# A change to a kernel

A Trainium2 kernel in Tile. Each change is traced through the code before it is run; then its result is given, and at the end why.

## The inputs

From the reference program:

~~~python
D_MODEL = 1024
BATCH = 1
SEQ = 512
DEPTH = 1
CHUNK = 64
RWKV_HEAD_DIM = 64
RWKV_WIDTH = D_MODEL
RWKV_HEADS = RWKV_WIDTH // RWKV_HEAD_DIM
CONV_WIDTH = D_MODEL
CONV_KERNEL = 31
DECAY_LORA = D_MODEL // 16
A_LORA = D_MODEL // 16
V_LORA = D_MODEL // 32
G_LORA = D_MODEL // 8
D_FF = -(-8 * D_MODEL // (3 * 256)) * 256
N_IN_COLS = 3 * RWKV_WIDTH + 2 * CONV_WIDTH + 2 * D_MODEL
RMS_EPS = 1e-6
LN_EPS = 1e-5
GN_EPS = 64e-5
kernel_name = 'rwkv7_conformer_gated_hybrid'
_drawn_inputs = setup_inputs
def setup_inputs(seed: int = 0) -> dict:
    key = jax.random.key(seed)
    ks = iter(jax.random.split(key, 48))
    def nrm(shape, scale):
        return jax.random.normal(next(ks), shape, jnp.float32) * scale
    def unif(shape, lo, hi):
        return jax.random.uniform(next(ks), shape, jnp.float32, lo, hi)
    L, D, RW, CW = DEPTH, D_MODEL, RWKV_WIDTH, CONV_WIDTH
    Lv = DEPTH - 1
    return {
        'x': nrm((BATCH, SEQ, D), 1.0),
        'pre_mix_norm': 1.0 + nrm((L, D), 0.05),
        'post_mix_norm': 1.0 + nrm((L, D), 0.05),
        'pre_ffn_norm': 1.0 + nrm((L, D), 0.05),
        'post_ffn_norm': 1.0 + nrm((L, D), 0.05),
        'w_in': nrm((L, D, N_IN_COLS), D ** -0.5),
        'mu_rkv': unif((L, 3, RW), 0.0, 1.0),
        'mu_wag': unif((L, 3, D), 0.0, 1.0),
        'decay_w0': unif((L, RW), -6.0, -1.0),
        'decay_w1': nrm((L, D, DECAY_LORA), D ** -0.5),
        'decay_w2': nrm((L, DECAY_LORA, RW), 0.5 * DECAY_LORA ** -0.5),
        'a_0': nrm((L, RW), 0.5),
        'a_1': nrm((L, D, A_LORA), D ** -0.5),
        'a_2': nrm((L, A_LORA, RW), 0.5 * A_LORA ** -0.5),
        'g_1': nrm((L, D, G_LORA), D ** -0.5),
        'g_2': nrm((L, G_LORA, RW), G_LORA ** -0.5),
        'vres_mu': unif((Lv, D), 0.0, 1.0),
        'vres_0': nrm((Lv, RW), 0.5),
        'vres_1': nrm((Lv, D, V_LORA), D ** -0.5),
        'vres_2': nrm((Lv, V_LORA, RW), 0.5 * V_LORA ** -0.5),
        'k_k': 0.85 + nrm((L, RW), 0.05),
        'k_a': 1.0 + nrm((L, RW), 0.05),
        'r_k': nrm((L, RWKV_HEADS, RWKV_HEAD_DIM), 0.1),
        'gn_w': 1.0 + nrm((L, RW), 0.05),
        'gn_b': nrm((L, RW), 0.01),
        'w_rwkv_out': nrm((L, RW, D), RW ** -0.5),
        'conv_dw': nrm((L, CONV_KERNEL, CW), CONV_KERNEL ** -0.5),
        'conv_b': nrm((L, CW), 0.01),
        'conv_ln_w': 1.0 + nrm((L, CW), 0.05),
        'conv_ln_b': nrm((L, CW), 0.01),
        'w_conv_out': nrm((L, CW, D), CW ** -0.5),
        'w_out': nrm((L, D, D), D ** -0.5),
        'ffn_w_gate': nrm((L, D, D_FF), D ** -0.5),
        'ffn_w_up': nrm((L, D, D_FF), D ** -0.5),
        'ffn_w_down': nrm((L, D_FF, D), D_FF ** -0.5),
    }
def setup_inputs(seed=0):
    import zlib
    import numpy as np
    out = dict(_drawn_inputs(seed))
    spreads = {}
    factors = {'decay_w1': 4.447, 'decay_w2': 4.448, 'gn_b': 8.0, 'conv_b': 4.913, 'conv_ln_b': 8.0}
    for name, (base, spread) in spreads.items():
        noise = np.random.default_rng([zlib.crc32(name.encode()), seed]).standard_normal(out[name].shape)
        drawn = base * np.exp(spread * noise) if base else spread * noise
        out[name] = __import__('jax').numpy.asarray(drawn.astype(out[name].dtype))
    for name, factor in factors.items():
        out[name] = (out[name] * factor).astype(out[name].dtype)
    return out
~~~

## The kernel

This version passes the check below.

~~~python
import math
from contextlib import ExitStack
import concourse.bass as bass
import concourse.tile as tile
from concourse import mybir
from concourse._compat import with_exitstack
F32 = mybir.dt.float32
F32R = mybir.dt.float32r
AF = mybir.ActivationFunctionType
ALU = mybir.AluOpType
AX = mybir.AxisListType
PSUM = bass.MemoryType.PSUM
P = 128
T = 512
D = 1024
NT = D // P
L = 64
NCH = T // L
HD = 64
B32 = 32
FF = 2816
NF = FF // P
KW = 31
WK = 4
PERIOD = 52.0
NCL = 4
CPERIOD = 96.0
CPERIOD2 = 24.0
CONV0 = 70.0
DTC = 0.6
PIN = False
POST = 42.0
LEAD = 8.0
DTF = 0.9
SOLVE = 14.0
CH0 = 0.0
CHP = 6.2
CHS = 1.4
C0 = math.exp(-0.5)
RMS_EPS = 1e-6
LN_EPS = 1e-5
GN_EPS = 64e-5
VECS = ["pre_mix_norm", "post_mix_norm", "pre_ffn_norm", "post_ffn_norm",
        "mu_r", "mu_k", "mu_v", "mu_w", "mu_a", "mu_g",
        "decay_w0", "a_0", "k_k", "k_a", "r_k", "gn_w", "gn_b",
        "conv_b", "conv_ln_w", "conv_ln_b"]
NV = len(VECS)
C_ID, C_CEN, C_BO = 0, 128, 256
C_STR, C_INC = 384, 448
C_SEL, C_SELV, C_ONE = 512, 514, 516
C_EYE, C_RST = 520, 776
NC = 776 + T
def _constants():
    import numpy as np
    c = np.zeros((P, NC), np.float32)
    p = np.arange(P)
    same = (p[:, None] // HD == p[None, :] // HD).astype(np.float32)
    c[:, C_ID:C_ID + P] = np.eye(P)
    c[:, C_CEN:C_CEN + P] = np.eye(P) - same / HD
    c[:, C_BO:C_BO + P] = same
    t = np.arange(L)
    c[:, C_STR:C_STR + L] = (p[:, None] % L) < t[None]
    c[:, C_INC:C_INC + L] = (p[:, None] % L) <= t[None]
    c[:, C_SEL:C_SEL + 2] = p[:, None] // HD == np.arange(2)[None]
    c[:, C_SELV:C_SELV + 2] = c[:, C_SEL:C_SEL + 2] / HD
    c[:, C_ONE] = 1.0 / D
    cls = (p // 8) % 4
    i, q = np.meshgrid(np.arange(B32), np.arange(8), indexing="ij")
    c[:, C_EYE:C_EYE + 256] = (i.reshape(1, -1) == 4 * q.reshape(1, -1) + cls[:, None])
    c[:, C_RST:C_RST + T] = (np.arange(T) % L != 0)[None]
    return c
@with_exitstack
def tile_hybrid_block(ctx, tc, xT, cst, prm, dwp, wl1, w2g, w_in, w_ro, w_co, w_o,
                      w_gt, w_up, w_dn, outT, dbg=None):
    nc = tc.nc
    V, G, S = nc.vector, nc.gpsimd, nc.scalar
    pinned = [False]
    class PE:
        @staticmethod
        def matmul(*a, **k):
            i = nc.tensor.matmul(*a, **k)
            return tc.keep_in_program_order(i) if pinned[0] else i
        @staticmethod
        def transpose(*a, **k):
            i = nc.tensor.transpose(*a, **k)
            return tc.keep_in_program_order(i) if pinned[0] else i
    def order(later, earlier):
        tc.add_manual_dep(later.ins, earlier.ins.name,
                          mybir.DependencyInfo(mybir.DependencyClass.NoSync,
                                               mybir.DependencyReason.DATA),
                          reason="psum accumulation order")
    cp = ctx.enter_context(tc.tile_pool(name="cp", bufs=1))
    wp = ctx.enter_context(tc.tile_pool(name="wp", bufs=3))
    tp = ctx.enter_context(tc.tile_pool(name="tp", bufs=1))
    sp = ctx.enter_context(tc.tile_pool(name="sp", bufs=2))
    pd = ctx.enter_context(tc.tile_pool(name="pd", bufs=2, space=PSUM))
    pm = ctx.enter_context(tc.tile_pool(name="pm", bufs=2, space=PSUM))
    pc = ctx.enter_context(tc.tile_pool(name="pc", bufs=1, space=PSUM))
    py = ctx.enter_context(tc.tile_pool(name="py", bufs=1, space=PSUM))
    def tmp(name, tag=None, bufs=1, cols=T):
        return tp.tile([P, cols], F32, tag=tag or name, bufs=bufs, name=name)
    def f(ap):
        return ap.bitcast(F32)
    cs = cp.tile([P, NC], F32, name="cs")
    pr = cp.tile([P, NV * NT], F32, name="pr")
    dw = cp.tile([P, NT * KW], F32, name="dw")
    drv = cp.tile([P, 7 * NT], F32, name="drv")
    ident = cs[:, C_ID:C_ID + P]
    cen = cs[:, C_CEN:C_CEN + P]
    bones = cs[:, C_BO:C_BO + P]
    m_str = cs[:, C_STR:C_STR + L]
    m_inc = cs[:, C_INC:C_INC + L]
    sel2 = cs[:, C_SEL:C_SEL + 2]
    sel2v = cs[:, C_SELV:C_SELV + 2]
    ones = cs[:, C_ONE:C_ONE + 1]
    eyeP = cs[:, C_EYE:C_EYE + 256]
    reset = cs[:, C_RST:C_RST + T]
    def vec(name, ct, lo=0, hi=P):
        j = VECS.index(name) * NT + ct
        return pr[lo:hi, j:j + 1]
    def vecs(name, n=1):
        j = VECS.index(name) * NT
        return pr[:, j:j + n * NT]
    D_OMR, D_OMK, D_OMV, D_W0H, D_A0H, D_KAH, D_KAO = range(7)
    def der(d, ct):
        return drv[:, d * NT + ct:d * NT + ct + 1]
    def split(src, hi, lo, eng=None):
        S.activation(out=hi, in_=src, func=AF.Copy)
        (eng or V).tensor_sub(lo, src, f(hi))
    def wload(wap, nk, eng=None):
        wf = wp.tile([P, nk * P], F32, tag="wf", name="wf")
        wh = wp.tile([P, nk * P], F32R, tag="wh", name="wh")
        wl = wp.tile([P, nk * P], F32R, tag="wl", name="wl")
        nc.sync.dma_start(out=wf, in_=wap)
        split(wf, wh, wl, eng)
        return wh, wl
    def acc3(ps, wh, wl, ks, rh, rl, first, last):
        n = len(ks)
        for j, k in enumerate(ks):
            a, b = wh[:, j * P:(j + 1) * P], wl[:, j * P:(j + 1) * P]
            PE.matmul(ps, lhsT=a, rhs=rh(k), start=first and j == 0, stop=False)
            PE.matmul(ps, lhsT=a, rhs=rl(k), start=False, stop=False)
            PE.matmul(ps, lhsT=b, rhs=rh(k), start=False, stop=last and j == n - 1)
    def dense(wap, rh, rl, eng=None, name="dn"):
        ps = pd.tile([P, T], F32, tag="dn", name=name)
        nk = wap.shape[1] // P
        for k0 in range(0, nk, WK):
            n = min(WK, nk - k0)
            wh, wl = wload(wap[:, k0 * P:(k0 + n) * P], n, eng)
            acc3(ps, wh, wl, range(k0, k0 + n), rh, rl, k0 == 0, k0 + n == nk)
        return ps
    def colstat(dst, src, rhs):
        for b in range(4):
            PE.matmul(dst(b), lhsT=src[:, b * P:(b + 1) * P], rhs=rhs, start=True, stop=True)
    def bcast(ps, lhs):
        for b in range(4):
            PE.matmul(ps[:, b * P:(b + 1) * P], lhsT=lhs(b), rhs=ident, start=True, stop=True)
    def bcast2(ps, r8, rx):
        S.activation(out=rx.rearrange("p (a v) -> p a v", v=HD),
                     in_=r8.unsqueeze(2).to_broadcast([P, 8, HD]), func=AF.Copy)
        bcast(ps, lambda b: rx[:, b * P:(b + 1) * P])
    def rstd_from(red, eps, n):
        a = sp.tile([P, n], F32, tag="st", bufs=6, name="ve")
        V.tensor_scalar_add(a, red, eps)
        b = sp.tile([P, n], F32, tag="st", bufs=6, name="sd")
        S.activation(out=b, in_=a, func=AF.Sqrt)
        r = sp.tile([P, n], F32, tag="st", bufs=6, name="rs")
        V.reciprocal(r, b)
        return r
    def all_rstd(ps_all, eps):
        red = sp.tile([P, 4], F32, tag="st", bufs=6, name="red")
        V.tensor_reduce(out=red, in_=ps_all, axis=AX.X, op=ALU.add)
        r = rstd_from(red, eps, 4)
        bc = pm.tile([P, T], F32, tag="sm", name="bc")
        bcast(bc, lambda b: r[:, b:b + 1].to_broadcast([P, P]))
        return bc
    ctx_h = ExitStack()
    hp = ctx_h.enter_context(tc.tile_pool(name="hp", bufs=1))
    HH = hp.tile([P, NT, T + 2], F32R, name="HH")
    HL = hp.tile([P, NT, T + 2], F32R, name="HL")
    hh = lambda k: HH[:, k, 2:T + 2]
    hl = lambda k: HL[:, k, 2:T + 2]
    hhs = lambda k: HH[:, k, 1:T + 1]
    hls = lambda k: HL[:, k, 1:T + 1]
    LH = hp.tile([P, T], F32R, name="LH")
    LL = hp.tile([P, T], F32R, name="LL")
    GH = hp.tile([P, T], F32R, name="GH")
    GL = hp.tile([P, T], F32R, name="GL")
    ctx_e = ExitStack()
    ep_ = ctx_e.enter_context(tc.tile_pool(name="early", bufs=1))
    xs = ep_.tile([P, NT, T], F32, name="xs")
    wa = ep_.tile([P, NT, 256], F32, name="wa")
    wb = ep_.tile([P, NT, 256], F32, name="wb")
    AH = ep_.tile([P, NT, 256], F32R, name="AH")
    AL = ep_.tile([P, NT, 256], F32R, name="AL")
    BH = ep_.tile([P, NT, 256], F32R, name="BH")
    BL = ep_.tile([P, NT, 256], F32R, name="BL")
    for k in range(NT):
        nc.sync.dma_start(out=xs[:, k, :], in_=xT[k * P:(k + 1) * P, :])
    nc.scalar.dma_start(out=cs, in_=cst)
    nc.scalar.dma_start(out=pr, in_=prm)
    nc.scalar.dma_start(out=wa, in_=wl1)
    nc.scalar.dma_start(out=dw, in_=dwp)
    for t_ in (HH, HL):
        G.memset(f(t_[:, :, 0:2]), 0.0)
    psx = pm.tile([P, 4, NT], F32, tag="sm", name="psx")
    for k in range(NT):
        sq = tmp("sq", bufs=2)
        S.activation(out=sq, in_=xs[:, k, :], func=AF.Square)
        colstat(lambda b: psx[:, b, k:k + 1], sq, ones)
    bcx = all_rstd(psx, RMS_EPS)
    for k in range(NT):
        V.scalar_tensor_tensor(out=xs[:, k, :], in0=xs[:, k, :], scalar=vec("pre_mix_norm", k),
                               in1=bcx, op0=ALU.mult, op1=ALU.mult)
        split(xs[:, k, :], hh(k), hl(k))
    V.tensor_scalar(out=drv[:, 0:3 * NT], in0=vecs("mu_r", 3), scalar1=-1.0, scalar2=1.0,
                    op0=ALU.mult, op1=ALU.add)
    V.tensor_scalar_mul(drv[:, 3 * NT:5 * NT], vecs("decay_w0", 2), 0.5)
    V.tensor_scalar_mul(drv[:, 5 * NT:6 * NT], vecs("k_a"), 0.5)
    V.tensor_scalar(out=drv[:, 6 * NT:7 * NT], in0=vecs("k_a"), scalar1=-0.5, scalar2=1.0,
                    op0=ALU.mult, op1=ALU.add)
    V.tensor_scalar_mul(dw, dw, 0.5)
    for (lo, hi, nm) in ((0, 64, "mu_w"), (64, 128, "mu_a"), (128, 256, "mu_g")):
        mu = vecs(nm).unsqueeze(2).to_broadcast([P, NT, hi - lo])
        V.tensor_mul(wb[:, :, lo:hi], wa[:, :, lo:hi], mu)
    V.tensor_sub(wa, wa, wb)
    split(wa, AH, AL)
    split(wb, BH, BL)
    for (lo, XH, XL) in ((0, LH, LL), (128, GH, GL)):
        ps = pd.tile([P, T], F32, tag="dn", name="lora")
        seq = []
        for k in range(NT):
            for (wh, wl, rh, rl) in ((AH, AL, hh, hl), (BH, BL, hhs, hls)):
                a, b = wh[:, k, lo:lo + P], wl[:, k, lo:lo + P]
                seq += [(a, rh(k)), (a, rl(k)), (b, rh(k))]
        for j, (w_, x_) in enumerate(seq):
            PE.matmul(ps, lhsT=w_, rhs=x_, start=j == 0, stop=j == len(seq) - 1)
        lo_f = tmp("lo_f", "ys")
        if lo == 0:
            S.activation(out=lo_f[0:64], in_=ps[0:64], func=AF.Tanh)
            S.activation(out=lo_f[64:128], in_=ps[64:128], func=AF.Copy)
        else:
            S.activation(out=lo_f, in_=ps, func=AF.Tanh, scale=0.5)
            S.activation(out=lo_f, in_=lo_f, func=AF.Identity, scale=0.5, bias=0.5)
        split(lo_f, XH, XL)
    ctx_e.close()
    ya = hp.tile([P, NT, T], F32, tag="ya", name="ya")
    ca = hp.tile([P, NT, T], F32, tag="ca", name="ca")
    cpad = []
    for j in range(2):
        t_ = hp.tile([P, KW - 1 + T], F32, tag=f"cpad{j}", bufs=1, name=f"cpad{j}")
        G.memset(t_[:, 0:KW - 1], 0.0)
        cpad.append(t_)
    ctx_w = ExitStack()
    kp = ctx_w.enter_context(tc.tile_pool(name="kp", bufs=2))
    Pbd = []
    for j in range(2):
        t_ = kp.tile([P, NCH, P], F32, tag=f"Pbd{j}", bufs=1, name=f"Pbd{j}")
        G.memset(t_, 0.0)
        Pbd.append(t_)
    Sbd = []
    for j in range(2):
        t_ = kp.tile([P, P], F32, tag=f"Sbd{j}", bufs=1, name=f"Sbd{j}")
        G.memset(t_, 0.0)
        Sbd.append(t_)
    def ktmp(name, bufs=1, cols=T):
        return kp.tile([P, cols], F32, tag=name, bufs=bufs, name=name)
    def lerp(ps, dmu, nm, ct):
        t_ = ktmp(nm, bufs=1 if nm == "mu_k" else 2)
        S.activation(out=t_, in_=ps, func=AF.Identity, scale=der(dmu, ct))
        V.scalar_tensor_tensor(out=t_[:, 1:T], in0=ps[:, 0:T - 1], scalar=vec(nm, ct),
                               in1=t_[:, 1:T], op0=ALU.mult, op1=ALU.add)
        return t_
    def ch3(ap):
        return ap.rearrange("p (c t) -> p c t", c=NCH)
    def low3(ps, h_, l_, lo, hi, cols, XH, XL):
        a, b = h_[lo:hi, cols], l_[lo:hi, cols]
        PE.matmul(ps, lhsT=a, rhs=XH[lo:hi], start=True, stop=False)
        PE.matmul(ps, lhsT=a, rhs=XL[lo:hi], start=False, stop=False)
        PE.matmul(ps, lhsT=b, rhs=XH[lo:hi], start=False, stop=True)
    E, O = slice(0, 64), slice(64, 128)
    st = [{} for _ in range(NT)]
    plan = []
    def at(ct, t):
        def add(fn):
            plan.append((ct * PERIOD + t, len(plan), fn))
            return fn
        return add
    solved = [None]
    def plan_dense(t0, dt, wap, then):
        d = {}
        def load(k0):
            d[k0] = wload(wap[:, k0 * P:(k0 + WK) * P], WK)
        def mm(k):
            if k == 0:
                d["ps"] = pd.tile([P, T], F32, tag="dn", name="dn")
            k0 = k // WK * WK
            wh, wl = d[k0]
            j = k - k0
            cols = slice(j * P, (j + 1) * P)
            acc3(d["ps"], wh[:, cols], wl[:, cols], [k], hh, hl, k == 0, k == NT - 1)
        for k0 in range(0, NT, WK):
            at(0, t0 + 3 * dt * k0 - LEAD)(lambda k0=k0: load(k0))
        for k in range(NT):
            at(0, t0 + 3 * dt * k)(lambda k=k: mm(k))
        at(0, t0 + 3 * dt * NT)(lambda: then(d["ps"]))
    DT = PERIOD / 72 * DTF
    DL = 24 * DT
    CHT = max(2 * DL + 14.0 + SOLVE, 3 * DL + 4.0) + CH0
    def plan_decay(ct):
        s_ = st[ct]
        @at(ct, 0.0)
        def _():
            w2f = wp.tile([P, 256], F32, tag="w2f", bufs=1, name="w2f")
            w2h = wp.tile([P, 256], F32R, tag="w2h", bufs=3, name="w2h")
            w2l = wp.tile([P, 256], F32R, tag="w2l", bufs=3, name="w2l")
            nc.sync.dma_start(out=w2f, in_=w2g[ct])
            split(w2f, w2h, w2l)
            s_["g2"] = (w2h, w2l)
            zw = pm.tile([P, T], F32, tag="sm", name="zw")
            low3(zw, w2h, w2l, 0, 64, slice(0, P), LH, LL)
            cum = ktmp("cum")
            S.activation(out=cum, in_=zw, func=AF.Tanh, scale=0.5, bias=der(D_W0H, ct))
            S.activation(out=cum, in_=cum, func=AF.Identity, scale=0.5, bias=0.5)
            V.tensor_tensor_scan(out=cum, data0=reset, data1=cum, initial=0.0,
                                 op0=ALU.mult, op1=ALU.add)
            ep = ktmp("ep", cols=NCH * (L + 1)).rearrange("p (c t) -> p c t", c=NCH)
            G.memset(ep[:, :, 0:1], 1.0)
            S.activation(out=ep[:, :, 1:L + 1], in_=ch3(cum), func=AF.Exp, scale=-C0)
            S.activation(out=cum, in_=cum, func=AF.Exp, scale=C0)
            dL = sp.tile([P, NCH], F32, tag="dL", bufs=3, name="dL")
            V.tensor_copy(out=dL, in_=ep[:, :, L])
            za = pm.tile([P, T], F32, tag="sm", name="za")
            low3(za, w2h, w2l, 64, 128, slice(0, P), LH, LL)
            tha = ktmp("tha")
            S.activation(out=tha, in_=za, func=AF.Tanh, scale=0.5, bias=der(D_A0H, ct))
            kf = ktmp("kf")
            S.activation(out=kf, in_=tha, func=AF.Identity, scale=der(D_KAH, ct),
                         bias=der(D_KAO, ct))
            s_.update(cum=cum, ep=ep, dL=dL, tha=tha, kf=kf)
    def plan_keys(ct):
        s_ = st[ct]
        def keys(ps):
            s_["tk"] = lerp(ps, D_OMK, "mu_k", ct)
        plan_dense(ct * PERIOD, DT, w_in[NT + ct], keys)
        @at(ct, DL + 2.0)
        def _():
            tk, kf = s_["tk"], s_["kf"]
            sq = ktmp("kkn")
            S.activation(out=sq, in_=tk, func=AF.Square, scale=vec("k_k", ct))
            ss = pm.tile([P, 4, 2], F32, tag="sm", name="ss")
            colstat(lambda b: ss[:, b, :], sq, sel2)
            n0 = sp.tile([P, 4, 2], F32, tag="n0", bufs=1, name="n0")
            V.tensor_scalar_max(n0, ss, 1e-24)
            n1 = sp.tile([P, 4, 2], F32, tag="n1", bufs=1, name="n1")
            S.activation(out=n1, in_=n0, func=AF.Sqrt)
            n2 = sp.tile([P, 4, 2], F32, tag="n2", bufs=1, name="n2")
            V.reciprocal(n2, n1)
            bc = pm.tile([P, T], F32, tag="sm", name="bck")
            bcast2(bc, n2.rearrange("p a b -> p (a b)"), ktmp("kkn"))
            s_["bc"] = bc
            V.tensor_mul(kf, kf, tk)
        @at(ct, DL + 5.0)
        def _():
            tk, kf, tha, cum, ep = (s_[n] for n in ("tk", "kf", "tha", "cum", "ep"))
            kkn = ktmp("kkn")
            V.scalar_tensor_tensor(out=kkn, in0=tk, scalar=vec("k_k", ct), in1=s_["bc"],
                                   op0=ALU.mult, op1=ALU.mult)
            AR = kp.tile([P, NCH, 3, L], F32, tag="AR", name="AR")
            bk = kp.tile([P, NCH, 2 * L], F32, tag="bk", bufs=1, name="bk")
            V.scalar_tensor_tensor(out=tha, in0=tha, scalar=1.0, in1=kkn,
                                   op0=ALU.add, op1=ALU.mult)
            V.tensor_mul(ch3(kkn), ch3(kkn), ep[:, :, 0:L])
            V.scalar_tensor_tensor(out=tha, in0=tha, scalar=-0.5, in1=cum,
                                   op0=ALU.mult, op1=ALU.mult)
            V.tensor_mul(cum, kf, cum)
            for (R, s2, lo) in ((E, 0, 0), (O, 2, L)):
                S.activation(out=AR[R, :, s2, :], in_=ch3(kkn)[R], func=AF.Copy)
                S.activation(out=bk[R, :, lo:lo + L], in_=ch3(tha)[R], func=AF.Copy)
                S.activation(out=bk[R, :, L - lo:2 * L - lo], in_=ch3(cum)[R], func=AF.Copy)
            s_.update(AR=AR, bk=bk)
    def plan_recept(ct):
        s_ = st[ct]
        def recept(ps):
            s_["tr"] = lerp(ps, D_OMR, "mu_r", ct)
        plan_dense(ct * PERIOD + DL, DT, w_in[ct], recept)
        @at(ct, 2 * DL + 1.5)
        def _():
            tr = s_["tr"]
            V.tensor_mul(s_["AR"][:, :, 1, :], ch3(tr), s_["ep"][:, :, 1:L + 1])
            V.scalar_tensor_tensor(out=tr, in0=tr, scalar=vec("r_k", ct), in1=s_["kf"],
                                   op0=ALU.mult, op1=ALU.mult)
    def plan_inner(ct):
        s_ = st[ct]
        def inner(hc, par):
            if hc == 0 and par == 0:
                s_["Mt"] = kp.tile([P, NCH, L], F32, tag="Mt", bufs=1, name="Mt")
                s_["GR"] = kp.tile([P, NCH, 2, L], F32, tag="GR", name="GR")
            Mt, GR, AR, bk = (s_[n] for n in ("Mt", "GR", "AR", "bk"))
            cc = slice(hc * 4, hc * 4 + 4)
            R, Q, c0 = ((E, O, 0), (O, E, L))[par]
            ps = pm.tile([P, 4, P], F32, tag="sm", name="gps")
            for c in range(4):
                PE.matmul(ps[:, c, :], lhsT=bk[R, hc * 4 + c, :],
                          rhs=AR[R, hc * 4 + c, par:par + 2, :], start=True, stop=True)
            sm = lambda rows: m_str[rows].unsqueeze(1).to_broadcast([64, 4, L])
            V.tensor_mul(Mt[R, cc, :], ps[R, :, c0:c0 + L], sm(R))
            V.tensor_mul(AR[Q, cc, 2 * par, :], ps[Q, :, c0:c0 + L], sm(Q))
            V.tensor_mul(GR[:, cc, par, :], ps[:, :, L - c0:2 * L - c0],
                         m_inc.unsqueeze(1).to_broadcast([P, 4, L]))
        for j, (hc, par) in enumerate(((0, 0), (0, 1), (1, 0), (1, 1))):
            at(ct, 2 * DL + 3.0 + 2.0 * j)(lambda hc=hc, par=par: inner(hc, par))
        @at(ct, 2 * DL + 2.0)
        def _():
            bkT = kp.tile([P, NCH, P], F32, tag="bkT", name="bkT")
            for hc in range(2):
                ps = pm.tile([P, 4, P], F32, tag="sm", name="tps")
                for c in range(4):
                    PE.transpose(ps[:, c, :], s_["bk"][:, hc * 4 + c, :], ident)
                S.activation(out=bkT[:, hc * 4:hc * 4 + 4, :], in_=ps, func=AF.Copy)
            s_["bkT"] = bkT
    def plan_solve(ct):
        s_ = st[ct]
        @at(ct, 2 * DL + 11.0)
        def _():
            Mt = s_["Mt"]
            for q in (1, 3):
                R = slice(q * B32, (q + 1) * B32)
                S.activation(out=Mt[R, :, 0:B32], in_=Mt[R, :, B32:L], func=AF.Copy)
            Mo = kp.tile([P, B32, B32], F32, tag="Mo", bufs=1, name="Mo")
            V.transpose(out=Mo.rearrange("p a b -> p (a b)"),
                        in_=Mt[:, :, 0:B32].rearrange("p c t -> p t c").unsqueeze(2)
                        .to_broadcast([P, B32, 4, NCH]))
            Ps = kp.tile([P, B32, 8], F32, tag="Ps", bufs=1, name="Ps")
            S.activation(out=Ps.rearrange("p a b -> p (a b)"), in_=eyeP, func=AF.Copy)
            s_.update(Mo=Mo, Ps=Ps)
        def step(j):
            Mo, Ps = s_["Mo"], s_["Ps"]
            q0 = j // 4
            n = 8 - q0
            tt = kp.tile([P, j, n], F32, tag="tt", bufs=2, name="tt")
            V.tensor_mul(tt, Mo[:, j, 0:j].unsqueeze(2).to_broadcast([P, j, n]),
                         Ps[:, j, q0:8].unsqueeze(1).to_broadcast([P, j, n]))
            solved[0] = V.tensor_add(Ps[:, 0:j, q0:8], Ps[:, 0:j, q0:8], tt)
        for j in range(B32 - 1, 0, -1):
            at(ct, 2 * DL + 12.0 + SOLVE * (B32 - 1 - j) / B32)(lambda j=j: step(j))
        @at(ct, 2 * DL + 12.2 + SOLVE)
        def _():
            Mt, Ps = s_["Mt"], s_["Ps"]
            P32 = kp.tile([P, NCH, B32], F32, tag="P32", bufs=1, name="P32")
            V.transpose(out=P32.rearrange("p c (q k) -> p q k c", q=8),
                        in_=Ps.rearrange("p i q -> p q i"))
            P32T = kp.tile([P, NCH, B32], F32, tag="P32T", bufs=1, name="P32T")
            V.transpose(out=P32T.rearrange("p c t -> p (c t)"),
                        in_=P32.rearrange("p c t -> p (c t)"))
            Wt = kp.tile([P, NCH, B32], F32, tag="Wt", bufs=1, name="Wt")
            R1 = [slice(h * 64, h * 64 + 32) for h in range(2)]
            R2 = [slice(h * 64 + 32, h * 64 + 64) for h in range(2)]
            for h in range(2):
                ps = pm.tile([P, NCH, B32], F32, tag="sb", bufs=1, name="wps")
                for c in range(NCH):
                    PE.matmul(ps[R2[h], c, :], lhsT=Mt[R1[h], c, B32:L], rhs=P32T[R1[h], c, :],
                              start=True, stop=True)
                S.activation(out=Wt[R2[h]], in_=ps[R2[h]], func=AF.Copy)
            pb = Pbd[ct % 2]
            for q in range(4):
                R = slice(q * B32, (q + 1) * B32)
                S.activation(out=pb[R, :, q * B32:(q + 1) * B32], in_=P32[R], func=AF.Copy)
            for h in range(2):
                ps = pm.tile([P, NCH, B32], F32, tag="sb", bufs=1, name="xps")
                for c in range(NCH):
                    PE.matmul(ps[R1[h], c, :], lhsT=Wt[R2[h], c, :], rhs=P32[R2[h], c, :],
                              start=True, stop=True)
                S.activation(out=pb[R1[h], :, h * 64 + 32:h * 64 + 64], in_=ps[R1[h]],
                             func=AF.Copy)
            s_["pb"] = pb
    def plan_values(ct):
        s_ = st[ct]
        def values(ps):
            s_["bv"] = lerp(ps, D_OMV, "mu_v", ct)
        plan_dense(ct * PERIOD + 2 * DL, DT, w_in[2 * NT + ct], values)
        @at(ct, 3 * DL + 3.0)
        def _():
            tv = s_["bv"]
            UV = kp.tile([P, NCH, 2, L], F32, tag="UV", name="UV")
            ps = pm.tile([P, NCH, L], F32, tag="sb", bufs=1, name="vps")
            for c in range(NCH):
                for par, Q in ((0, O), (1, E)):
                    PE.matmul(ps[Q, c, :], lhsT=tv[:, c * L:(c + 1) * L],
                              rhs=cen[:, par * 64:par * 64 + 64], start=True, stop=True)
            S.activation(out=UV[O, :, 0, :], in_=ps[O], func=AF.Copy)
            S.activation(out=UV[E, :, 1, :], in_=ps[E], func=AF.Copy)
            G.memset(UV[E, 0, 0, :], 0.0)
            G.memset(UV[O, 0, 1, :], 0.0)
            ps = pm.tile([P, T], F32, tag="sb", bufs=1, name="bps")
            PE.matmul(ps, lhsT=bones, rhs=s_["tr"], start=True, stop=True)
            V.tensor_mul(tv, ps, tv)
            s_["UV"] = UV
    def plan_chain(ct):
        s_ = st[ct]
        def step(c):
            AR, UV = s_["AR"], s_["UV"]
            if c == 0:
                s_["yp"] = py.tile([P, NCH, L], F32, tag="y", name="yp")
                s_["last"] = None
            zt = pc.tile([P, 3, L], F32, tag="ch", name="zt")
            for par, R in ((0, E), (1, O)):
                PE.matmul(zt[R, 0, :], lhsT=AR[:, c, 2 * par, :], rhs=UV[:, c, par, :],
                          start=True, stop=True)
            zs = sp.tile([P, L], F32, tag="zs", name="zs")
            S.activation(out=zs, in_=zt[:, 0, :], func=AF.Copy)
            s_.update(zt=zt, zs=zs)
        def step1(c):
            UV, pb, zt, zs = (s_[n] for n in ("UV", "pb", "zt", "zs"))
            PE.matmul(zt[:, 1, :], lhsT=pb[:, c, :], rhs=zs, start=True, stop=True)
            for par, R in ((0, E), (1, O)):
                S.activation(out=UV[R, c, par, :], in_=zt[R, 1, :], func=AF.Copy)
        def step2(c):
            bkT, UV, dL, zt = (s_[n] for n in ("bkT", "UV", "dL", "zt"))
            if c < NCH - 1:
                for par, R in ((0, E), (1, O)):
                    PE.matmul(zt[R, 2, :], lhsT=bkT[:, c, par * 64:par * 64 + 64],
                              rhs=UV[:, c, par, :], start=True, stop=True)
                for par, R in ((0, E), (1, O)):
                    o_ = UV[R, c + 1, par, :]
                    if c == 0:
                        V.tensor_scalar_mul(o_, zt[R, 2, :], dL[R, c:c + 1])
                    else:
                        V.scalar_tensor_tensor(out=o_, in0=zt[R, 2, :], scalar=dL[R, c:c + 1],
                                               in1=s_["SdL"][R], op0=ALU.mult, op1=ALU.add)
        def step3(c):
            AR, GR, UV, dL, yp = (s_[n] for n in ("AR", "GR", "UV", "dL", "yp"))
            seq = []
            if c > 0:
                seq.append(PE.matmul(yp[:, c, :], lhsT=Sbd[c % 2], rhs=AR[:, c, 1, :],
                                     start=True, stop=False, skip_group_check=True))
            for par, R in ((0, E), (1, O)):
                seq.append(PE.matmul(yp[R, c, :], lhsT=UV[:, c, par, :], rhs=GR[:, c, par, :],
                                     start=c == 0, stop=True, skip_group_check=True))
            for a_ in seq:
                if s_["last"] is not None:
                    order(a_, s_["last"])
                s_["last"] = a_
            if c < NCH - 1:
                sb = Sbd[(c + 1) % 2]
                if c + 1 < NCH - 1:
                    s_["SdL"] = sp.tile([P, L], F32, tag="SdL", name="SdL")
                for par, R in ((0, E), (1, O)):
                    if c + 1 < NCH - 1:
                        S.activation(out=s_["SdL"][R], in_=UV[R, c + 1, par, :],
                                     func=AF.Identity, scale=dL[R, c + 1:c + 2])
                    S.activation(out=sb[R, par * 64:par * 64 + 64], in_=UV[R, c + 1, par, :],
                                 func=AF.Copy)
        for c in range(NCH):
            for j, fn in enumerate((step, step1, step2, step3)):
                at(ct, CHT + CHP * c + CHS * j)(lambda c=c, fn=fn: fn(c))
    def plan_finish(ct):
        s_ = st[ct]
        @at(ct, CHT + CHP * NCH + 0.3)
        def _():
            yp = s_["yp"].rearrange("p c t -> p (c t)")
            sq = ktmp("sqy")
            S.activation(out=sq, in_=yp, func=AF.Square)
            ys = tmp("ys")
            S.activation(out=ys, in_=yp, func=AF.Identity, scale=vec("gn_w", ct))
            ss = pm.tile([P, 4, 2], F32, tag="fi", bufs=1, name="ssy")
            colstat(lambda b: ss[:, b, :], sq, sel2v)
            r = rstd_from(ss.rearrange("p a b -> p (a b)"), GN_EPS, 8)
            bc = pm.tile([P, T], F32, tag="fi", bufs=1, name="bcy")
            bcast2(bc, r, ktmp("sqy"))
            V.tensor_mul(ys, ys, bc)
            V.scalar_tensor_tensor(out=ys, in0=ys, scalar=vec("gn_b", ct), in1=s_["bv"],
                                   op0=ALU.add, op1=ALU.add)
            gp = pm.tile([P, T], F32, tag="fi", bufs=1, name="gp")
            low3(gp, *s_["g2"], 0, P, slice(P, 2 * P), GH, GL)
            V.tensor_mul(ya[:, ct, :], ys, gp)
            s_.clear()
    TM = (NT - 1) * PERIOD + CHT + CHP * NCH + 4.0
    def conv_at(ct):
        return CONV0 + min(ct, NCL) * CPERIOD + max(ct - NCL, 0) * CPERIOD2
    def plan_conv(ct):
        cv = {}
        t0 = conv_at(ct)
        cb = cpad[ct % 2]
        def gate(ps):
            cv["th"] = tmp("th")
            S.activation(out=cv["th"], in_=ps, func=AF.Tanh, scale=0.5)
        def value(ps):
            V.scalar_tensor_tensor(out=cb[:, KW - 1:], in0=cv["th"], scalar=1.0,
                                   in1=ps, op0=ALU.add, op1=ALU.mult)
        dc = 24 * DTC
        plan_dense(t0 - 2 * dc - 1.0, DTC, w_in[4 * NT + ct], gate)
        plan_dense(t0 - dc - 1.0, DTC, w_in[3 * NT + ct], value)
        o_ = ca[:, ct, :]
        tap = lambda j: dw[:, ct * KW + j:ct * KW + j + 1]
        def step(j):
            if j == 0:
                a_ = V.tensor_scalar(out=o_, in0=cb[:, 0:T], scalar1=tap(0),
                                     scalar2=vec("conv_b", ct), op0=ALU.mult, op1=ALU.add)
            else:
                a_ = V.scalar_tensor_tensor(out=o_, in0=cb[:, j:j + T], scalar=tap(j), in1=o_,
                                            op0=ALU.mult, op1=ALU.add)
            if solved[0] is not None:
                order(a_, solved[0])
        for j in range(KW):
            at(0, t0 + 0.01 + j * (conv_at(ct + 1) - t0 - 1.0) / KW)(lambda j=j: step(j))
    for ct in range(NT):
        for pl in (plan_decay, plan_keys, plan_recept, plan_inner, plan_solve, plan_values,
                   plan_chain, plan_finish, plan_conv):
            pl(ct)
    ctx_m = ExitStack()
    mid = {}
    @at(0, TM)
    def _():
        ctx_w.close()
        mp = ctx_m.enter_context(tc.tile_pool(name="mp", bufs=1))
        mid["mp"] = mp
        xp = ctx.enter_context(tc.tile_pool(name="xp", bufs=1, side="right"))
        mid["xp"] = xp
        mid["SC"] = mp.tile([P, NT, T], F32, tag="m0", name="SC")
        mid["T1"] = mp.tile([P, NT, T], F32, tag="m1", name="T1")
        mid["YH"] = xp.tile([P, NT, T], F32R, tag="x", name="YH")
        mid["YL"] = mp.tile([P, NT, T], F32R, tag="m2", name="YL")
    def gate_c(m):
        pz = dense(w_in[6 * NT + m], hh, hl)
        S.activation(out=mid["SC"][:, m, :], in_=pz, func=AF.Sigmoid)
    def gate_r(m):
        pz = dense(w_in[5 * NT + m], hh, hl)
        S.activation(out=mid["T1"][:, m, :], in_=pz, func=AF.Sigmoid)
        pq = dense(w_ro[m], lambda k: mid["YH"][:, k, :], lambda k: mid["YL"][:, k, :])
        V.tensor_mul(mid["T1"][:, m, :], mid["T1"][:, m, :], pq)
    for m in range(NT):
        at(0, TM + 1.0 + POST + 5.2 * m)(lambda m=m: gate_c(m))
        at(0, TM + 2.0 + 3.0 * m)(
            lambda m=m: split(ya[:, m, :], mid["YH"][:, m, :], mid["YL"][:, m, :]))
        at(0, TM + 43.0 + POST + 10.4 * m)(lambda m=m: gate_r(m))
    TC = max(conv_at(NT), TM + 2.0)
    @at(0, TC + 1.0)
    def _():
        psl = pm.tile([P, 4, NT], F32, tag="sm", name="psl")
        for k in range(NT):
            colstat(lambda b: psl[:, b, k:k + 1], ca[:, k, :], ones)
        mean = sp.tile([P, 4], F32, tag="st", bufs=6, name="mean")
        V.tensor_reduce(out=mean, in_=psl, axis=AX.X, op=ALU.add)
        bcm = pm.tile([P, T], F32, tag="sm", name="bcm")
        bcast(bcm, lambda b: mean[:, b:b + 1].to_broadcast([P, P]))
        psv = pm.tile([P, 4, NT], F32, tag="sm", name="psv")
        for k in range(NT):
            V.tensor_sub(ca[:, k, :], ca[:, k, :], bcm)
            sq = tmp("sqc", "sq", 2)
            S.activation(out=sq, in_=ca[:, k, :], func=AF.Square)
            colstat(lambda b: psv[:, b, k:k + 1], sq, ones)
        bcv = all_rstd(psv, LN_EPS)
        CH = hp.tile([P, NT, T], F32R, tag="ya", name="CH")
        CL = mid["mp"].tile([P, NT, T], F32R, tag="m3", name="CL")
        for k in range(NT):
            V.scalar_tensor_tensor(out=ca[:, k, :], in0=ca[:, k, :],
                                   scalar=vec("conv_ln_w", k), in1=bcv,
                                   op0=ALU.mult, op1=ALU.mult)
            S.activation(out=ca[:, k, :], in_=ca[:, k, :], func=AF.Silu,
                         bias=vec("conv_ln_b", k))
            split(ca[:, k, :], CH[:, k, :], CL[:, k, :])
        mid["CH"], mid["CL"] = CH, CL
    def merge(m):
        pq = dense(w_co[m], lambda k: mid["CH"][:, k, :], lambda k: mid["CL"][:, k, :])
        if m == 0:
            mid["MH"] = hp.tile([P, NT, T], F32R, tag="ca", name="MH")
            mid["ML"] = mid["mp"].tile([P, NT, T], F32R, tag="m2", name="ML")
        g1 = mid["SC"][:, m, :]
        V.tensor_mul(g1, g1, pq)
        V.tensor_add(g1, g1, mid["T1"][:, m, :])
        split(g1, mid["MH"][:, m, :], mid["ML"][:, m, :])
    for m in range(NT):
        at(0, max(TC + 15.0, TM + POST + 130.0) + 5.2 * m)(lambda m=m: merge(m))
    for t_, _, fn in sorted(plan, key=lambda e: e[:2]):
        pinned[0] = PIN and t_ < TM
        fn()
    pinned[0] = False
    MH, ML, xp = mid["MH"], mid["ML"], mid["xp"]
    mo = xp.tile([P, NT, T], F32, tag="x", name="mo")
    psn = pm.tile([P, 4, NT], F32, tag="sm", name="psn")
    for m in range(NT):
        ps = dense(w_o[m], lambda k: MH[:, k, :], lambda k: ML[:, k, :])
        S.activation(out=mo[:, m, :], in_=ps, func=AF.Copy)
        sq = tmp("sqm", "sq", 2)
        S.activation(out=sq, in_=ps, func=AF.Square)
        colstat(lambda b: psn[:, b, m:m + 1], sq, ones)
    ctx_m.close()
    ctx_h.close()
    fp = ctx.enter_context(tc.tile_pool(name="fp", bufs=1))
    FHH = fp.tile([P, NT, T], F32R, tag="fhh", name="FHH")
    FHL = fp.tile([P, NT, T], F32R, name="FHL")
    FH = fp.tile([P, NF, T], F32R, name="FH")
    FL = fp.tile([P, NF, T], F32R, name="FL")
    bc = all_rstd(psn, RMS_EPS)
    psn2 = pm.tile([P, 4, NT], F32, tag="sm", name="psn2")
    for m in range(NT):
        xr = tmp("xr", "ga", 2)
        nc.sync.dma_start(out=xr, in_=xT[m * P:(m + 1) * P, :])
        V.scalar_tensor_tensor(out=mo[:, m, :], in0=mo[:, m, :], scalar=vec("post_mix_norm", m),
                               in1=bc, op0=ALU.mult, op1=ALU.mult)
        V.tensor_add(mo[:, m, :], mo[:, m, :], xr)
        sq = tmp("sqn", "sq", 2)
        S.activation(out=sq, in_=mo[:, m, :], func=AF.Square)
        colstat(lambda b: psn2[:, b, m:m + 1], sq, ones)
    bc = all_rstd(psn2, RMS_EPS)
    for m in range(NT):
        t_ = tmp("h2", "th")
        V.scalar_tensor_tensor(out=t_, in0=mo[:, m, :], scalar=vec("pre_ffn_norm", m),
                               in1=bc, op0=ALU.mult, op1=ALU.mult)
        split(t_, FHH[:, m, :], FHL[:, m, :])
    fh = lambda k: FHH[:, k, :]
    fl = lambda k: FHL[:, k, :]
    for m in range(NF):
        pg = dense(w_gt[m], fh, fl)
        sg = tmp("sg", "ga", 2)
        S.activation(out=sg, in_=pg, func=AF.Silu)
        pu = dense(w_up[m], fh, fl)
        V.tensor_mul(sg, sg, pu)
        split(sg, FH[:, m, :], FL[:, m, :])
    psn = pm.tile([P, 4, NT], F32, tag="sm", name="psn3")
    dn = fp.tile([P, NT, T], F32, tag="fhh", name="dn")
    for m in range(NT):
        ps = dense(w_dn[m], lambda k: FH[:, k, :], lambda k: FL[:, k, :])
        S.activation(out=dn[:, m, :], in_=ps, func=AF.Copy)
        sq = tmp("sqf", "sq", 2)
        S.activation(out=sq, in_=ps, func=AF.Square)
        colstat(lambda b: psn[:, b, m:m + 1], sq, ones)
    bc = all_rstd(psn, RMS_EPS)
    for m in range(NT):
        V.scalar_tensor_tensor(out=dn[:, m, :], in0=dn[:, m, :], scalar=vec("post_ffn_norm", m),
                               in1=bc, op0=ALU.mult, op1=ALU.mult)
        V.tensor_add(dn[:, m, :], dn[:, m, :], mo[:, m, :])
        nc.sync.dma_start(out=outT[m * P:(m + 1) * P, :], in_=dn[:, m, :])
def _mtiles(w):
    k, m = w.shape
    return w.reshape(k // P, P, m // P, P).transpose(2, 1, 0, 3).reshape(m // P, P, k)
def _cols(v):
    return v.reshape(NT, P).T
def _layout(inputs):
    import numpy as np
    a = {n: np.asarray(v) for n, v in inputs.items()}
    vecs = []
    for n in VECS:
        if n in ("mu_r", "mu_k", "mu_v"):
            v = a["mu_rkv"][0, "rkv".index(n[3])]
        elif n in ("mu_w", "mu_a", "mu_g"):
            v = a["mu_wag"][0, "wag".index(n[3])]
        else:
            v = a[n][0].reshape(-1)
        vecs.append(_cols(v))
    low = np.concatenate([a["decay_w1"][0], a["a_1"][0], a["g_1"][0]], axis=1)
    w2a2 = np.concatenate([a["decay_w2"][0], a["a_2"][0]], axis=0)
    w2g = np.concatenate([w2a2.reshape(P, NT, P), a["g_2"][0].reshape(P, NT, P)], axis=2)
    lay = {
        "xT": a["x"][0].T,
        "cst": _constants(),
        "prm": np.concatenate(vecs, axis=1),
        "dwp": a["conv_dw"][0].reshape(KW, NT, P).transpose(2, 1, 0).reshape(P, NT * KW),
        "wl1": low.reshape(NT, P, 256).transpose(1, 0, 2).reshape(P, NT * 256),
        "w2g": w2g.transpose(1, 0, 2),
        "w_in": _mtiles(a["w_in"][0]),
        "w_ro": _mtiles(a["w_rwkv_out"][0]),
        "w_co": _mtiles(a["w_conv_out"][0]),
        "w_o": _mtiles(a["w_out"][0]),
        "w_gt": _mtiles(a["ffn_w_gate"][0]),
        "w_up": _mtiles(a["ffn_w_up"][0]),
        "w_dn": _mtiles(a["ffn_w_down"][0]),
    }
    return {n: np.ascontiguousarray(v) for n, v in lay.items()}
def kernel(**inputs):
    import numpy as _np
    import concourse.bacc as _bacc
    import concourse.tile as _tile
    from concourse import mybir as _mybir
    from concourse.bass_utils import run_bass_kernel_spmd as _run
    nc = _bacc.Bacc("TRN2", target_bir_lowering=False, num_devices=1)
    arrays, args = {}, []
    for name, a in _layout(inputs).items():
        arrays[f"in_{name}_dram"] = a
        args.append(nc.dram_tensor(f"in_{name}_dram", a.shape, _mybir.dt.from_np(a.dtype),
                                   kind="ExternalInput").ap())
    out = nc.dram_tensor("out_0_dram", (D, T), F32, kind="ExternalOutput").ap()
    with _tile.TileContext(nc) as tc:
        tile_hybrid_block(tc, *args, out)
    r = _run(nc, [arrays], core_ids=[0])
    return _np.ascontiguousarray(r.results[0]["out_0_dram"].T)[None]
~~~

## The check

Each version is built for the chip and then run in the instruction-level simulator with its race detector on. The run must end, and the outputs must be finite and agree with the reference within bounds. A version can fail by a data race, a semaphore race, a deadlock, NaN or inf, wrong values, a read of memory that it has not written, or a refusal by the build. The simulator fills memory that was never written with NaN and refuses most reads of bytes that still belong to an earlier tile. Tile gives a tile its slot at its first write; tiles of one tag take their slots in the order in which the code first writes them, while other ready work may be reordered; a deadlock over slots is found when the kernel is built. The race detector takes semaphore waits and drains, with what follows from them, as order. Queue order serves between TensorE's matmuls and transposes, except in the row-tile case below; on another engine it does not order a compute instruction's write after an earlier compute instruction's read, whatever the distance. It also counts as data races, when nothing orders them, two engines on one PSUM bank and 32-partition quadrant, reads included; two matmuls from different row tiles of one tiling mode into one bank and quadrant; and two Pool instructions in which different Q7 cores both read or both write the same 16 partitions, the cores being counted from each operand's start partition. A wait on an engine's compute instruction covers its earlier compute instructions. Most reads of SBUF or PSUM bytes last written under another tensor's name are refused, padding included.

## Change 1, to the kernel above

~~~diff
--- before.py
+++ after.py
@@ -22,16 +22,18 @@
 NF = FF // P
 KW = 31
 WK = 4
-PERIOD = 52.0
+PERIOD = 46.0
 NCL = 4
 CPERIOD = 96.0
-CPERIOD2 = 24.0
-CONV0 = 70.0
+CPERIOD2 = 46.0
+DTZ = 0.25
+CONV0 = 90.0
 DTC = 0.6
 PIN = False
-POST = 42.0
-LEAD = 8.0
-DTF = 0.9
+POST = 2.0
+TZO = 0.0
+LEAD = 14.0
+DTF = 0.7
 SOLVE = 14.0
 CH0 = 0.0
 CHP = 6.2
@@ -251,6 +253,8 @@
         t_ = hp.tile([P, KW - 1 + T], F32, tag=f"cpad{j}", bufs=1, name=f"cpad{j}")
         G.memset(t_[:, 0:KW - 1], 0.0)
         cpad.append(t_)
+    ctx_q = ExitStack()
+    kq = ctx_q.enter_context(tc.tile_pool(name="kq", bufs=1))
     ctx_w = ExitStack()
     kp = ctx_w.enter_context(tc.tile_pool(name="kp", bufs=2))
     Pbd = []
@@ -264,7 +268,8 @@
         G.memset(t_, 0.0)
         Sbd.append(t_)
     def ktmp(name, bufs=1, cols=T):
-        return kp.tile([P, cols], F32, tag=name, bufs=bufs, name=name)
+        pool = kp if name == "sqy" or name == "mu_v" else kq
+        return pool.tile([P, cols], F32, tag=name, bufs=bufs, name=name)
     def lerp(ps, dmu, nm, ct):
         t_ = ktmp(nm, bufs=1 if nm == "mu_k" else 2)
         S.activation(out=t_, in_=ps, func=AF.Identity, scale=der(dmu, ct))
@@ -575,9 +580,10 @@
             low3(gp, *s_["g2"], 0, P, slice(P, 2 * P), GH, GL)
             V.tensor_mul(ya[:, ct, :], ys, gp)
             s_.clear()
+    TZ = NT * PERIOD + TZO
     TM = (NT - 1) * PERIOD + CHT + CHP * NCH + 4.0
     def conv_at(ct):
-        return CONV0 + min(ct, NCL) * CPERIOD + max(ct - NCL, 0) * CPERIOD2
+        return CONV0 + min(ct, NCL) * CPERIOD + (max(ct - NCL, 0) // 2) * CPERIOD2
     def plan_conv(ct):
         cv = {}
         t0 = conv_at(ct)
@@ -588,9 +594,10 @@
         def value(ps):
             V.scalar_tensor_tensor(out=cb[:, KW - 1:], in0=cv["th"], scalar=1.0,
                                    in1=ps, op0=ALU.add, op1=ALU.mult)
-        dc = 24 * DTC
-        plan_dense(t0 - 2 * dc - 1.0, DTC, w_in[4 * NT + ct], gate)
-        plan_dense(t0 - dc - 1.0, DTC, w_in[3 * NT + ct], value)
+        dt = DTC if ct < NCL else DTZ
+        td = t0 - 1.0 - 48 * dt * (2 - (ct - NCL) % 2 if ct >= NCL else 1)
+        plan_dense(td, dt, w_in[4 * NT + ct], gate)
+        plan_dense(td + 24 * dt, dt, w_in[3 * NT + ct], value)
         o_ = ca[:, ct, :]
         tap = lambda j: dw[:, ct * KW + j:ct * KW + j + 1]
         def step(j):
@@ -603,7 +610,7 @@
             if solved[0] is not None:
                 order(a_, solved[0])
         for j in range(KW):
-            at(0, t0 + 0.01 + j * (conv_at(ct + 1) - t0 - 1.0) / KW)(lambda j=j: step(j))
+            at(0, t0 + 0.01 + j * (CPERIOD - 1.0 if ct < NCL else CPERIOD2 - 1.0) / KW)(lambda j=j: step(j))
     for ct in range(NT):
         for pl in (plan_decay, plan_keys, plan_recept, plan_inner, plan_solve, plan_values,
                    plan_chain, plan_finish, plan_conv):
@@ -617,24 +624,24 @@
         mid["mp"] = mp
         xp = ctx.enter_context(tc.tile_pool(name="xp", bufs=1, side="right"))
         mid["xp"] = xp
-        mid["SC"] = mp.tile([P, NT, T], F32, tag="m0", name="SC")
         mid["T1"] = mp.tile([P, NT, T], F32, tag="m1", name="T1")
         mid["YH"] = xp.tile([P, NT, T], F32R, tag="x", name="YH")
         mid["YL"] = mp.tile([P, NT, T], F32R, tag="m2", name="YL")
-    def gate_c(m):
-        pz = dense(w_in[6 * NT + m], hh, hl)
-        S.activation(out=mid["SC"][:, m, :], in_=pz, func=AF.Sigmoid)
+    def gate_c(m, ps):
+        tag = ("mu_k", "kkn", "tha", "cum", "kf", "ep", "mu_r", "mu_r")[m]
+        mid["SC", m] = kq.tile([P, T], F32, tag=tag, bufs=2 if tag == "mu_r" else 1, name="SC")
+        S.activation(out=mid["SC", m], in_=ps, func=AF.Sigmoid)
     def gate_r(m):
         pz = dense(w_in[5 * NT + m], hh, hl)
         S.activation(out=mid["T1"][:, m, :], in_=pz, func=AF.Sigmoid)
         pq = dense(w_ro[m], lambda k: mid["YH"][:, k, :], lambda k: mid["YL"][:, k, :])
         V.tensor_mul(mid["T1"][:, m, :], mid["T1"][:, m, :], pq)
     for m in range(NT):
-        at(0, TM + 1.0 + POST + 5.2 * m)(lambda m=m: gate_c(m))
+        plan_dense(TZ + 24 * DTZ * m, DTZ, w_in[6 * NT + m], lambda ps, m=m: gate_c(m, ps))
         at(0, TM + 2.0 + 3.0 * m)(
             lambda m=m: split(ya[:, m, :], mid["YH"][:, m, :], mid["YL"][:, m, :]))
-        at(0, TM + 43.0 + POST + 10.4 * m)(lambda m=m: gate_r(m))
-    TC = max(conv_at(NT), TM + 2.0)
+        at(0, TM + POST + 10.4 * m)(lambda m=m: gate_r(m))
+    TC = max(conv_at(NT - 1) + CPERIOD2 + 0.1, TM + 2.0)
     @at(0, TC + 1.0)
     def _():
         psl = pm.tile([P, 4, NT], F32, tag="sm", name="psl")
@@ -666,12 +673,12 @@
         if m == 0:
             mid["MH"] = hp.tile([P, NT, T], F32R, tag="ca", name="MH")
             mid["ML"] = mid["mp"].tile([P, NT, T], F32R, tag="m2", name="ML")
-        g1 = mid["SC"][:, m, :]
+        g1 = mid["SC", m]
         V.tensor_mul(g1, g1, pq)
         V.tensor_add(g1, g1, mid["T1"][:, m, :])
         split(g1, mid["MH"][:, m, :], mid["ML"][:, m, :])
     for m in range(NT):
-        at(0, max(TC + 15.0, TM + POST + 130.0) + 5.2 * m)(lambda m=m: merge(m))
+        at(0, max(TC + 15.0, TM + POST + 85.0) + 5.2 * m)(lambda m=m: merge(m))
     for t_, _, fn in sorted(plan, key=lambda e: e[:2]):
         pinned[0] = PIN and t_ < TM
         fn()
@@ -686,6 +693,7 @@
         S.activation(out=sq, in_=ps, func=AF.Square)
         colstat(lambda b: psn[:, b, m:m + 1], sq, ones)
     ctx_m.close()
+    ctx_q.close()
     ctx_h.close()
     fp = ctx.enter_context(tc.tile_pool(name="fp", bufs=1))
     FHH = fp.tile([P, NT, T], F32R, tag="fhh", name="FHH")
~~~

### Trace

1. The diff, in order.
 - Constants: PERIOD 46, CPERIOD2 46, DTZ 0.25, CONV0 90, POST 2, TZO 0, LEAD 14, DTF 0.7. They set the times by which `plan` is sorted, so they set code order.
 - New pool `kq`, opened between `hp` and `kp`; `ktmp` uses it except for `sqy` and `mu_v`.
 - New `TZ`; `conv_at` pairs tiles from ct 4 on.
 - `plan_conv`: new `td`, `dt` and tap spacing; touches `cpad`, tags `wf/wh/wl` (3 slots) and `dn` (2 PSUM slots).
 - The tile `SC` with tag `m0` goes; `gate_c` puts eight `SC` tiles in `kq` tags and is fed by `plan_dense`.
 - `gate_r` moves to `TM + POST + 10.4 * m`; `TC` and the merge times change; `merge` reads `mid["SC", m]`; `ctx_q.close()` is added.

2. Times. DT = 46/72·0.7 = 0.447 and DL = 10.73. CHT = max(21.47+28, 32.2+4) = 49.47. TM = 322+49.47+49.6+4 = 425.07. TZ = 368. `conv_at` gives 90, 186, 282, 378, 474, 474, 520, 520.

3. Pool nesting and space. Opened: hp, kq, kp. Closed: kp at TM, then mp, kq, hp, so the order is last in, first out. While `kp` lives, the split only moves tiles between two pools. In the middle phase `kq` holds cum, tha, kf, kkn, mu_k (10240 B), ep (2080) and two mu_r (4096), 16416 B, while m0 (16384 B) goes. Growth is 32 B. The sum cp 7008, wp 25600, tp 12288, sp about 1500, hp 78208, kq 16416, mp 49152, xp 16384 is about 206560 B, against about 208 KiB usable by the Trainium skill's SBUF page. Space holds.

4. Do the `SC` tiles take slots still needed? SC 0 is written at TZ+6 = 374 under `mu_k`; the last `tk` read is at 322+DL+5 = 337.7. The `kf` and `ep` reads end at 345; `tr` is last read at 357, while SC 6 and 7 are written at 410 and 416. An `ep` slot holds 520 columns, enough for 512. Each `SC` is fully written by the Sigmoid before `merge` reads it. Nothing is lost here.

5. `cpad` reuse from ct 4. For ct 6, td = 520−1−24 = 495, gate 495 to 501, value 501 to 507, so `value` writes `cpad[0][:, 30:]` at 507. The taps of ct 4 read `cpad[0]` at 474.01 + j·45/31: j=0 at 474.01, j=22 at 505.9, j=23 at 507.4, j=30 at 517.6. Are taps 23 to 30 coded after the overwrite? Yes. Tile keeps code order for true dependences, so these eight taps use channels of ct 6. That is a wrong result for ct 4. For ct 7 the write falls at 519, after ct 5's last tap at 517.6, so that pair is intact.

6. `gate_r` against the split of `ya`. `split(ya[:, m, :], mid["YH"]...)` stands at TM+2+3m: 427.07, 430.07, ..., 448.07. `gate_r(0)` stands at TM+2 = 427.07, after split 0 by list index. Its `pq` dense reads `mid["YH"][:, k, :]` for k = 0 to 7. Has anything written k = 1 to 7 by then? No; those writes are coded later. `gate_r(1)` at 437.47 has k up to 3. `gate_r(2)` at 447.87 still lacks k = 7. So matmuls read parts of YH and YL that hold nothing of their own: a refused read, or NaN, once the simulator gets there.

7. Slots of `wh` and `dn`, which the build settles before any run. `plan_dense` issues `load(k0)` LEAD = 14 ahead of its matmuls. With dt = 0.25 a group of four k lasts 3 units, so five loads can be coded ahead, against three slots. Among planned denses alone, loads and uses come in one order, and each `ps` opens in time order, so a late load merely waits for an earlier use.

8. An inline `dense()` differs: its loads and its `ps` come at one point of the code. `gate_r(1)` at 437.47 finds one early load, coded at 435 for use at 449. Two slots of `wh` are left, and its four loads can cycle through them, so it goes through.

9. `gate_r(2)` at 447.87. Loads coded before it for conv ct 4 and 5 stand at 435, 438, 441, 444, 447, with uses at 449, 452, 455, 458, 461. Call them L1 to L5. Their matmuls all come after 447.87 in code; the first `ps` of ct 4's gate is first written at 449. L1, L2 and L3 fill the three slots of `wh` (and of `wl`); L4 waits for L1's release. The first load of `gate_r(2)`, G1, stands behind L4 and L5 in the same tag, so it waits too.

10. Can the scheduler run L1's matmuls early and free its slot? Their `ps` is a tile of tag `dn`, coded after the `pz` and `pq` of `gate_r(2)` in the same tag. Tiles of one tag are first written in code order, so that `ps` waits for `pz`. The first write of `pz` is a matmul with `lhsT` from G1's `wh`. The ring: G1 needs L1 to L3 freed; L1 needs conv's `ps`; that `ps` needs `pz` written; `pz` needs G1. Two slots in `dn` do not help, since the block is the order of first writes.

11. Is the ring already in the earlier version? There LEAD was 8 and conv's dt 0.6, a group lasting 7.2, so about two loads were coded ahead, leaving at least one slot of `wh` for an inline dense. The new constants carry five. `gate_r(3)` at 458.27 meets a like pile-up.

12. Weighing. The slot ring of steps 9 and 10 follows from code order alone and appears while the kernel is built. The early read of YH (step 6) and the overwritten `cpad[0]` (step 5) are equally certain but need a run. The forecast is a deadlock over the weight slots at the build, with the read of unwritten YH as the next candidate.

Verdict before the run: it deadlocks (chance of passing: 2 in 100).

### Result

The version deadlocked.

~~~text
DeadlockException: Deadlock detected!
Tile xr_7682 (needed by I-7683, InstDMACopy from kernel.py::707) is waiting for a slot of tag 'ga' of pool 'tp' (bufs=2); all of that tag's slots are held by xr_7662, xr_7672.
Tile wh_5928 (needed by I-5931, InstActivation from kernel.py::130) is waiting for a slot of tag 'wh' (without tag= or offset=, a tile's tag is its name) of pool 'wp' (bufs=3); all of that tag's slots are held by wh_5825, wh_5910, wh_5919.
Tile wf_5961 (needed by I-5964, InstDMACopy from kernel.py::136) is waiting for a slot of tag 'wf' (without tag= or offset=, a tile's tag is its name) of pool 'wp' (bufs=3); all of that tag's slots are held by wf_5927, wf_5936, wf_5943.
If the tiles on a line above must be live at the same time, raise bufs= for their tag or give some of them another tag.
  line 792, in kernel: with _tile.TileContext(nc) as tc:
~~~

## Trying a fix

Steps 9 and 10 found this ring: wh_5825, wh_5910 and wh_5919 are likely L1 to L3, wh_5928 is likely L4, and wf_5961 queues behind it. POST = 2.0 causes it, and step 6 too; the tap span causes step 5. All three are mended.

~~~diff
--- before.py
+++ after.py
@@ -31,5 +31,5 @@
 DTC = 0.6
 PIN = False
-POST = 2.0
+POST = 95.0
 TZO = 0.0
 LEAD = 14.0
@@ -611,5 +611,5 @@
                 order(a_, solved[0])
         for j in range(KW):
-            at(0, t0 + 0.01 + j * (CPERIOD - 1.0 if ct < NCL else CPERIOD2 - 1.0) / KW)(lambda j=j: step(j))
+            at(0, t0 + 0.01 + j * (CPERIOD - 1.0 if ct < NCL else CPERIOD2 - 14.0) / KW)(lambda j=j: step(j))
     for ct in range(NT):
         for pl in (plan_decay, plan_keys, plan_recept, plan_inner, plan_solve, plan_values,
~~~

`gate_r(0)` moves to 520.07, after the last planned dense ends at 519 and the last split at 448.07, so no early load stands before an inline dense. `gate_r(7)` at 592.87 precedes `merge(0)` at 605.07, which reuses tag m2. The last tap of ct 4 moves to 504.98, before `value` at 507. No tile is added. The remaining risk is a hidden fault in the shorter PERIOD, where successive chains overlap narrowly. Chance of passing: 85 in 100.

The patched version passed the check.

The pass confirms that the two edits together suffice for the check; the patched version was not run on a chip. The patch cures the slot ring. No run tested the tap span alone, so that hunk is not proven. "POST = 2.0 causes it" names one share: `LEAD = 14.0` and `DTZ = 0.25` also feed the ring. Given up is the early place of `gate_r` in the code: it begins at TM + 95, against TM + 85 before change 1, and `merge(0)` moves from 581.1 to 605.07. The rest of change 1 stays. Planning its loads, after the splits, was another place to mend, which no run tried.

## Why change 1 failed

The rule that decides is the check's: tiles of one tag are first written in the order of the code, so ready matmuls cannot pass an inline dense whose PSUM tile comes first in `dn`. Before the change, conv groups lasted 7.2 against `LEAD = 8.0`, which left a `wh` slot for an inline dense, and `gate_r` began at TM + 85, after every split.

On a chip. The build stops while the instructions are being ordered, so no program exists and nothing reaches a chip.

The trace in hindsight. The forecast was right. Steps 9 and 10 decided it, and they hold. The result bears out step 10's answer that the scheduler could not free the first load early.

Steps 5 and 6 name further faults, which no run showed by themselves. The patched version has neither: the last tap of ct 4 stands at 504.98, before `value` of ct 6 at 507, and `gate_r` starts at TM + 95, after the last split at TM + 23.

To carry over. When planned weight loads are moved further ahead of their matmuls, or an inline dense is moved in among them, count the loads coded but unused at each inline dense against the weight slots. Where they fill every slot, check whether the oldest one's matmuls write a PSUM tile opened before the inline one.
